# A change to a kernel

A Trainium2 kernel in raw Bass. Each change is traced through the code before it is run; then its result is given, and at the end why.

## The inputs

From the reference program:

~~~python
D_MODEL = 1024
BATCH = 1
SEQ = 128
DEPTH = 2
DEC_BATCH = 1
DEC_SEQ = 512
PAST_LEN = 128
GRID_W = 64
HEAD_DIM = 64
MLA_HEADS = 6
MLA_Q_LORA = 256
MLA_KV_LORA = 128
MLA_NOPE = 64
MLA_ROPE = 32
MLA_V = 64
NA_HEADS = 4
NA_WIN_ROWS = 8
NA_WIN_COLS = 16
GQA_HEADS = 6
GQA_KV_HEADS = 2
MIX_W = MLA_HEADS * MLA_V + NA_HEADS * HEAD_DIM + GQA_HEADS * HEAD_DIM
D_FF = -(-8 * D_MODEL // (3 * 256)) * 256
ROPE_THETA = 10000.0
Q_BLOCK = 128
EPS = 1e-6
NEG_INF = -1e30
OFF_CKV = MLA_Q_LORA
OFF_KROPE = OFF_CKV + MLA_KV_LORA
OFF_NA = OFF_KROPE + MLA_ROPE
OFF_GQA = OFF_NA + 3 * NA_HEADS * HEAD_DIM
OFF_GK = OFF_GQA + GQA_HEADS * HEAD_DIM
OFF_GV = OFF_GK + GQA_KV_HEADS * HEAD_DIM
IN_COLS = OFF_GV + GQA_KV_HEADS * HEAD_DIM
kernel_name = 'hybrid_mla_natten_gqa_diffusion_step'
~~~

The reference program's inputs, by name, type and shape:

~~~text
x_prompt: float32 [1, 128, 1024]
x_sample: float32 [1, 512, 1024]
cache_mla_ckv: float32 [1, 2, 128, 128]
cache_mla_krope: float32 [1, 2, 128, 32]
cache_na_k: float32 [1, 2, 128, 4, 64]
cache_na_v: float32 [1, 2, 128, 4, 64]
cache_gqa_k: float32 [1, 2, 128, 2, 64]
cache_gqa_v: float32 [1, 2, 128, 2, 64]
c: float32 [1, 1024]
c_ctx: float32 [1024]
w_ada: float32 [2, 1024, 6144]
b_ada: float32 [2, 6144]
norm_mix_g: float32 [2, 1024]
norm_ffn_g: float32 [2, 1024]
w_in: float32 [2, 1024, 1824]
mla_q_norm_g: float32 [2, 256]
mla_kv_norm_g: float32 [2, 128]
w_q_up: float32 [2, 256, 576]
w_kv_up: float32 [2, 128, 768]
na_rpb: float32 [2, 4, 15, 31]
gqa_q_norm_g: float32 [2, 64]
gqa_k_norm_g: float32 [2, 64]
w_out: float32 [2, 1024, 1024]
w_gate: float32 [2, 1024, 2816]
w_up: float32 [2, 1024, 2816]
w_down: float32 [2, 2816, 1024]
final_norm_g: float32 [1024]
~~~

## The kernel

This version passes the check below. Parts that the changes do not touch are left out, as marked.

~~~python
from contextlib import ExitStack
import concourse.bass as bass
from concourse import mybir
F32 = mybir.dt.float32
F32R = mybir.dt.float32r
ALU = mybir.AluOpType
ACT = mybir.ActivationFunctionType
AX = mybir.AxisListType
P = 128
DM = 1024
KD = DM // P
LAT, CTX, T = 512, 128, 640
HALF = T // 2
NT = T // P
DEPTH = 2
EPS = 1e-6
GRID_W, ROWS = 64, 8
OFF_CKV, OFF_KR, OFF_G = 256, 384, 416
G_K = OFF_G + 384
G_V = OFF_G + 512
OFF_NA = G_V + 128
# ... lines 22 to 28 left out
NADA = 48
ADA1 = 16
RING1, RING2 = 8, 3
BY_PE = 10
FIRST = list(range(BY_PE, ADA1))
GATE = list(range(40, NADA))
REST = list(range(ADA1, GATE[0]))
REST_AT = [0, 0, 5, 10, 15, 20, 24]
NEXT = list(range(ADA1)) + GATE
THREE = (3, 5, 7, 10)
AHEAD = [NEXT[2 * b - 2 + sum(t < b for t in THREE):2 * b + sum(t <= b for t in THREE)] if b else [] for b in range(FB)]
ORDER = [list(range(BY_PE, NADA)), NEXT + REST]
# ... lines 41 to 86 left out
def schedule():
# ... lines 88 to 119 left out
    for t in range(NT):
        extra[2 * (25 + 2 * t)].append(("G1", t))
        extra[2 * (26 + 2 * t)].append(("G2", t))
    for t in range(4):
        for j in range(4):
            extra[2 * (28 + 4 * t + j)].append(("GR", t, j))
# ... lines 126 to 138 left out
            order.append(("TP", k // 10 - 1))
        order += extra[2 * n]
        if 0 <= k < len(trans):
            order.append(trans[k])
        if prompt:
            order.append(("OF", k // 10 - 1))
        order += extra[2 * n + 1]
    order += [("OL", NP - 1), ("OP", NP - 1)]
    return order
SCHED = schedule()
HEAD0 = [("M",) + s for s in prep_steps(0)]
MISC = [s[1:] for s in HEAD0 + SCHED if s[0] == "M"]
MISC_AT = {s: n for n, s in enumerate(MISC)}
NM = len(MISC)
# ... lines 153 to 159 stand in the diff
    return {"Qa": 4, "Qb": 5}.get(what, 7) if g == 0 else 7
def latent_bank(e):
    return {0: 1, 1: 3, 2: 6, 3: 1}[e]
def query_bank(n):
    return 1 + 2 * (n % 2)
def kind_of_pair(pair):
    return HEADS[2 * pair][0]
def v_at(pair):
    return pair if pair < 2 else pair - 3
def last_t_of(g):
    return T_AT[("T", g, 4)]
def build(nc, a, out):
    ctx = ExitStack()
    with ctx:
        def sem(name):
            return ctx.enter_context(nc.semaphore(name))
        def sb(name, shape, dt=F32, scope=ctx):
            return scope.enter_context(nc.sbuf_tensor(name, shape, dt))
        x = sb("x", [P, KD, T])
        s0 = ExitStack()
        pT3 = sb("pT3", [P, 2, 512], F32R, s0)
        still = sb("still", [P, 512], F32R, s0)
        s0.close()
        ada_w = sb("ada_w", [P, 2, DM])
        mod = sb("mod", [P, DEPTH, NADA, 2])
        coef = sb("coef", [P, 2, KD, 2])
        s16 = ExitStack()
        junk_f = sb("junk_f", [P, 2 * T], mybir.dt.bfloat16, s16)
        s16.close()
        rstd = sb("rstd", [P, T])
# ... lines 190 to 193 left out
        b_ada = sb("b_ada", [P, DEPTH, NADA])
        norm_g = sb("norm_g", [P, DEPTH, 2, KD])
        fin_g = sb("fin_g", [P, KD])
        qn_g = sb("qn_g", [P, DEPTH, 2])
        s15 = ExitStack()
        silu_f = sb("silu_f", [P, 2, DM], F32, s15)
        s15.close()
# ... lines 201 to 208 left out
        rope = sb("rope", [P, 4, 2, 96])
# ... lines 210 to 216 left out
        s1 = ExitStack()
# ... lines 218 to 223 left out
        s1.close()
        s7 = ExitStack()
        ada_n = sb("ada_n", [P, BY_PE // 2, KD, 2 * P], F32, s7)
        s7.close()
        s12 = ExitStack()
        hT_f = sb("hT_f", [P, KD, 2, T], F32, s12)
        s12.close()
        hT = sb("hT", [P, KD, 2, T], F32R)
        s13 = ExitStack()
        hS1 = sb("hS1", [P, 4, 4, HALF], F32R, s13)
        hS2 = sb("hS2", [P, 4, 4, HALF], F32R, s13)
        act2 = sb("act2", [P, 2, 2, T], F32R, s13)
        wlo = sb("wlo", [P, 14, 512], F32R, s13)
        whi = sb("whi", [P, 14, 512], F32R, s13)
        dlo = sb("dlo", [P, 2, DM], F32R, s13)
        dhi = sb("dhi", [P, 2, DM], F32R, s13)
        s13.close()
        s14 = ExitStack()
        hS1_f = sb("hS1_f", [P, 4, 4, HALF], F32, s14)
        h_all = sb("h_all", [P, 4, 4, HALF], F32, s14)
        sb("pad_act2", [P, 2, 2, T], F32, s14)
        wraw = sb("wraw", [P, 14, 512], F32, s14)
        sb("pad_whi", [P, 14, 512], F32, s14)
        draw = sb("draw", [P, 2, DM], F32, s14)
        s14.close()
        s2 = ExitStack()
        tn = sb("tn", [P, 2, T], F32, s2)
        hf = sb("hf", [P, 2, T], F32, s2)
        sq = sb("sq", [P, 2, T], F32, s2)
        ada_w1 = sb("ada_w1", [P, RING1 - RING2, DM], F32, s2)
        sb("pad_z", [P, NT * IN_COLS - 6 * T - (RING1 - RING2) * DM], F32, s2)
        silu_c = sb("silu_c", [P, 2, DM], F32, s2)
        s2.close()
        s9 = ExitStack()
        sb("pad_s", [P, 4 * T], F32, s9)
        sq4 = sb("sq4", [P, 4, T], F32, s9)
        s9.close()
        s3 = ExitStack()
        sb("pad_a", [P, 6 * T], F32, s3)
        wo_raw = sb("wo_raw", [P, 2, KD, P], F32, s3)
        wo = sb("wo", [P, 2, 2, KD, P], F32R, s3)
        s3.close()
# ... lines 266 to 268 left out
        s4 = ExitStack()
# ... lines 270 to 273 left out
        ada_wq = sb("ada_wq", [P, RING2 - 2, DM], F32, s4)
        s4.close()
# ... lines 276 to 292 left out
        cond_in = sem("cond_in")
# ... lines 294 to 302 left out
        ada_done = sem("ada_done")
# ... lines 304 to 338 left out
        g_norm = sem("g_norm")
        g_roped = sem("g_roped")
# ... lines 341 to 360 left out
        pT_hi = sem("pT_hi")
        pT_ready = sem("pT_ready")
# ... lines 363 to 398 left out
        dots = sem("dots")
# ... lines 400 to 411 left out
            v = V[:, pair % 2, q, t0:t0 + n, :]
            return bass.AP(tensor=v.tensor, offset=v.offset, ap=[list(v.ap[0]), [192, n], [128, 2], [1, 64]])
        def v_sources(g, q):
            kind, h = HEADS[g]
            pair = g // 2
            res = []
            for slot in range(2):
                c0 = NA_V + 64 * (h + slot) if kind == "na" else G_V + 64 * ((h + slot) // 3)
                cc = 64 * (h + slot) if kind == "na" else 64 * ((h + slot) // 3)
                cache = vc_na if kind == "na" else vc_g
                d0 = 128 * slot
                res.append((V[:, pair % 2, q, 0:NT, d0:d0 + 64], z[:, 0:NT, c0:c0 + 64], V[:, pair % 2, 0, 0:NT, d0:d0 + 64]))
                res.append((V[:, pair % 2, q, 5, d0:d0 + 64], cache[:, cc:cc + 64], V[:, pair % 2, 0, 5, d0:d0 + 64]))
            return res
        def ring_of(l, t):
            if l and t not in REST:
                return 2, NEXT.index(t)
            if t >= GATE[0]:
                return 2, t - GATE[0]
            return (RING2, t - ADA1) if t in REST else (RING1, t - BY_PE)
        def ada_slot(l, t):
            ring, n = ring_of(l, t)
            slot = n % ring
            if slot < 2:
                where = ada_w[:, slot]
            elif slot < RING2:
                where = ada_wq[:, slot - 2]
            else:
                where = ada_w1[:, slot - RING2]
            return where, ada_in[slot], 16 * (len(slot_users(l, t)) + 1), dot_at(l, t)
        def dot_at(l, t):
            return l * len(ORDER[0]) + ORDER[l].index(t)
        def slot_users(l, t):
            slot = ring_of(l, t)[1] % ring_of(l, t)[0]
            tiles = [(m, u) for m in range(l + 1) for u in ORDER[m]][:dot_at(l, t)]
            return [(m, u) for m, u in tiles if ring_of(m, u)[1] % ring_of(m, u)[0] == slot]
        def pT_at(n, q, c0, c1):
            return pT3[:, q, c0:c1] if n % 3 == 2 else pT[:, n % 3, q, c0:c1]
        def in_flight(u, lag):
            return ([u - lag] if u >= lag else []) + (list(range(UNITS - lag, UNITS)) if u == UNITS - 1 else [])
        def reciprocals(ve, l, u):
            for w in in_flight(u, 2):
                ve.wait_ge(exp_done, l * UNITS + w + 1)
                ve.reciprocal(rinv[:, w:w + 1], rsum[:, w:w + 1]).then_inc(rinv_ready, 1)
        def window(eng, l, h):
            v = a["rpb"][l, h, :]
            src = bass.AP(tensor=v.tensor, offset=v.offset, ap=[[15, 16], [1, 8], [1, WIN]])
            eng.dma_start(win[:, 0:WIN], src).then_inc(win_in if h else win_first, 16)
        def norm_unit(po, l, u):
            g, i = u // 5, u % 5
            kind = HEADS[g][0]
            if i == 4:
                t = probs_p[:, g % 4, :]
# ... lines 465 to 480 left out
        def first_piece(hf_):
            return rstd[:, hf_ * HALF:(hf_ + 1) * HALF]
# ... lines 483 to 486 left out
        def _(sp):
            def quarters(l, m, b, after):
                src = a["gate_q" if m == 0 else "up_q"][l, b]
# ... lines 490 to 493 left out
                sp.dma_start(wraw[:, s + A11:s + S2 + 1], src[0].unsqueeze(1).broadcast_to([P, 3, 512])).then_inc(quarter_in[m], 16)
                if after is not None:
                    sp.wait_ge(product_ps[m], after + 6)
                sp.dma_start(wraw[:, s + S1:s + A22 + 1], src[3].unsqueeze(1).broadcast_to([P, 2, 512])).then_inc(quarter_in[m], 16)
# ... lines 498 to 500 left out
            def ada_load(l, t):
                dst, arrived, _, _ = ada_slot(l, t)
                before = slot_users(l, t)
                if before:
                    m, u = before[-1]
                    sp.wait_ge(dots, 2 * dot_at(m, u) + 2)
                sp.dma_start(dst, a["w_adaT"][l, t * P:(t + 1) * P, :]).then_inc(arrived, 16)
# ... lines 508 to 512 left out
            for l in range(DEPTH):
                if l == 0:
# ... lines 515 to 521 left out
                    sp.dma_start(silu_c[:], a["cond"].unsqueeze(0).broadcast_to([P, 2, DM])).then_inc(cond_in, 16)
                    ada_load(0, FIRST[0])
                    ada_load(0, FIRST[1])
                    x_load(0)
                    ada_n_load(1)
                    ada_load(0, FIRST[2])
                    x_load(1)
                    ada_load(0, FIRST[3])
                    ada_n_load(2)
                    ada_load(0, FIRST[4])
# ... lines 532 to 534 left out
                    ada_load(0, FIRST[5])
# ... lines 536 to 542 left out
                if l:
                    sp.wait_ge(y_ps, l * XD)
                    sp.wait_ge(silu_done, 2)
                    sp.dma_start(silu_c[:], silu_f[:]).then_inc(cond_in, 16)
                    sp.wait_ge(dots, 2 * dot_at(l, NEXT[-1]) + 2)
                    sp.wait_ge(cond_in, 48)
# ... lines 549 to 557 left out
                for c in range(1, IC):
# ... lines 559 to 562 left out
                    for t in REST[REST_AT[c]:REST_AT[c + 1]]:
                        ada_load(l, t)
                sp.wait_ge(wq_ready, l + 1)
                sp.wait_ge(dots, 2 * dot_at(l, REST[-1]) + 2)
                sp.dma_start(wkv_raw[:], a["w_kv_up"][l]).then_inc(wkv_in, 16)
                tile = NT - 1
                sp.wait_ge(z_done, l * IC * NT + IC * NT)
                window(sp, l, 0)
                for name, c0, w in (("o_kr", OFF_KR, 32), ("o_nak", NA_K, 256), ("o_nav", NA_V, 256), ("o_gv", G_V, P)):
                    sp.dma_start(out[name][l], z[:, tile, c0:c0 + w]).then_inc(kv_out, 16)
                sp.wait_ge(c_norm, l * NT + NT)
                sp.dma_start(out["o_ckv"][l], z[:, tile, OFF_CKV:OFF_KR]).then_inc(norm_out, 16)
                for s in SCHED:
                    if s == ("G2", NT - 1):
                        sp.wait_ge(g_norm, l * NT + NT)
# ... lines 578 to 606 stand in the diff
                        ada_load(l + 1, t)
                ahead(1, False)
                sp.wait_ge(gu_ps, l * 8 + 8)
                quarters(l, 1, 1, None)
                for b in range(1, FB):
                    n = l * QB + b - 1
                    sp.wait_ge(y_ps, l * XD + KD + KD * b)
                    down_load(l, b)
                    ahead(b, True)
                    if b + 1 < FB:
                        quarters(l, 0, b + 1, 7 * n)
                        quarters(l, 1, b + 1, 7 * n)
                        ahead(b + 1, False)
            for k in range(KD):
# ... lines 621 to 623 left out
            sp.wait_ge(kv_out, DEPTH * 64)
            sp.wait_ge(norm_out, DEPTH * 32)
        @block.tensor
        def _(pe):
# ... lines 628 to 637 left out
            def spread_rstd(n):
                pe.wait_ge(rstd5_ready, n + 1)
                for t in range(NT):
                    m = pe.matmul(ps[:, 6 + t // 4, (t % 4) * P:(t % 4 + 1) * P], rstd5[:, t:t + 1].broadcast_to([P, P]), ident[:],
# ... lines 642 to 646 left out
            def end_norm(n):
                pe.wait_ge(acc_pool, n // 2 * (POOLED - 1))
                pe.wait_ge(x_done, n // 2 * XD - 2)
                token_sums(n, rstd, True, False)
# ... lines 651 to 656 left out
                if n < 2 * DEPTH:
# ... lines 658 to 662 left out
            prev7 = [None]
            def take7(l):
                done, per_layer, n = prev7[0]
                pe.wait_ge(done, l * per_layer + n)
            def misc_step(l, what, g):
# ... lines 668 to 677 left out
                if what in ("Qa", "Qb"):
                    if kind == "mla" and g == 4:
                        pe.wait_ge(q_roped, 8 * l + 8)
                    if kind == "gqa" and what == "Qa" and h == 0:
                        pe.wait_ge(g_roped, l * 4 + 4)
                        settled(pe, passed_pe)
                if what == "Qa" or (what == "Ka" and kind != "mla") or what in ("Qb", "QKb"):
                    ts_ = range(4) if what in ("Qa", "Ka") else [4]
                    for t in ts_:
                        o0 = (t % 4) * P
                        if kind == "mla":
                            m = pe.transpose(ps[0:96, 7, o0:o0 + P], qm[:, t, h * 96:(h + 1) * 96], ident[:])
                            if what == "QKb" and h < 2:
                                m = pe.transpose(ps[0:96, 7, P:2 * P], z[:, t, OFF_KR - 64:OFF_G], ident[:])
                        else:
                            qc = (NA_Q if kind == "na" else OFF_G) + 64 * h
                            kc = NA_K + 64 * h if kind == "na" else G_K + 64 * (h // 3)
                            c0 = kc if what == "Ka" else qc
                            if kind == "gqa" and what == "Ka" and h == 0 and t == 0:
                                pe.wait_ge(g_roped, l * 4 + 4)
                                pe.wait_ge(g_norm, l * NT + NT)
# ... lines 699 to 710 left out
                elif what == "Kpe":
                    for t in range(4):
                        m = pe.transpose(ps[0:96, bank, t * P:(t + 1) * P], z[:, t, OFF_KR - 64:OFF_G], ident[:])
                else:
                    tiles = [0, 1, 2, 3] if what == "Va" else [4, 5]
                    for n, t in enumerate(tiles):
# ... lines 717 to 721 left out
                if bank == 7:
                    prev7[0] = (misc_done, NM, MISC_AT[(what, g)] + 1)
# ... lines 724 to 758 left out
            for l in range(DEPTH):
                if l == 0:
# ... lines 761 to 764 left out
                    token_sums(0, rstd, True, True).then_inc(ss_done, 1)
# ... lines 766 to 773 left out
                for c in range(IC):
                    pe.wait_ge(wi_ready, l * IC + c + 1)
                    if c == 0:
                        for k in range(KD):
                            pe.wait_ge(h_ready, l * 2 * KD + k + 1)
                            for t in range(NT):
                                m = split_mm(ps[:, t, 0:ICW], hT[:, k, 0, t * P:(t + 1) * P], hT[:, k, 1, t * P:(t + 1) * P],
                                             wi[:, 0, 0, k, :], wi[:, 0, 1, k, :], k == 0, k == KD - 1)
                                if k == KD - 1:
                                    m.then_inc(z_ps, 1)
                        continue
                    for t in range(NT):
                        n = c * NT + t
                        if n >= 6:
                            pe.wait_ge(z_done, l * IC * NT + n - 5)
                        for k in range(KD):
                            m = split_mm(ps[:, n % 6, 0:ICW], hT[:, k, 0, t * P:(t + 1) * P], hT[:, k, 1, t * P:(t + 1) * P],
# ... lines 791 to 797 stand in the diff
                for e in range(3):
                    latents(l, e)
                pe.wait_ge(still_set, l + 1)
                keep_busy(2, 6)
                pending = []
                def flush(keep):
                    while len(pending) > keep:
                        pending.pop(0)()
                for s in SCHED:
                    if s[0] == "S":
                        _, g, i = s
                        kind = HEADS[g][0]
                        u, gb, kb = S_AT[s], g % 2, key_slot(g)[0]
                        if g == 4 and i == 0:
# ... lines 812 to 844 left out
                    elif s[0] == "T":
# ... lines 846 to 865 left out
                        def pv(g=g, mt=mt, n=n, a0=a0, a1=a1):
                            pair, slot = g // 2, g % 2
                            if slot == 0 and mt == 0:
# ... lines 869 to 879 left out
                            lh, ll = (V[:, pair % 2, q, vt, 64 * slot:64 * slot + P] for q in range(2))
                            m = split_mm(ps[:, 6, c0:c1], lh, ll, pT_at(n, 0, c0, c1), pT_at(n, 1, c0, c1),
                                         slot == 0 and mt == 0, False)
                            m.then_inc(pv_done, 1)
                        pending.append(pv)
                    elif s[0] == "TP":
# ... lines 886 to 889 left out
                        for slot in range(2):
                            m = pe.transpose(ps[:, 4 + n % 2, slot * P:(slot + 1) * P], probs_p[:, (2 * pair + slot) % 4, :], ident[:])
                        m.then_inc(pT_ps, 1)
                        flush(1)
                        def pvp(pair=pair, n=n):
                            pe.wait_ge(pT_ready, l * TS + n + 1)
                            take7(l)
                            for slot in range(2):
                                lh, ll = (V[:, pair % 2, q, 4, 64 * slot:64 * slot + P] for q in range(2))
                                c0, c1 = slot * P, (slot + 1) * P
                                m = split_mm(ps[:, 7, 0:P], lh, ll, pT_at(n, 0, c0, c1), pT_at(n, 1, c0, c1),
                                             slot == 0, slot == 1)
                            m.then_inc(pv_done, 1)
                            prev7[0] = (o_ready, 2 * NP, 2 * pair + 2)
# ... lines 904 to 935 left out
                token_sums(n, rstd, True, False)
# ... lines 937 to 971 left out
                def products(m, n):
                    for i, (bank, slot, name, start) in enumerate(PRODUCTS):
# ... lines 974 to 984 left out
                        for k in range(4):
                            cols = slice(k * P, (k + 1) * P)
                            i_ = split_mm(ps[:, 4 * m + bank, 0:HALF], whi[:, 7 * m + slot, cols], wlo[:, 7 * m + slot, cols],
# ... lines 988 to 1055 left out
        def _(sc):
# ... lines 1057 to 1072 left out
            def rms(n):
                sc.wait_ge(ss_done, n + 1)
                sums = ps[:, NORM_BANK[n], 0:2 * NT].rearrange("p (t a) -> p t a", a=2)[:, :, 0]
                sc.activation(rms5[:], sums, ACT.Sqrt, scale=1.0 / DM, bias=eps[:]).then_inc(rms_ready, 1)
# ... lines 1077 to 1174 left out
            for l in range(DEPTH):
                if l == 0:
# ... lines 1177 to 1181 left out
                    sc.wait_ge(cond_in, 16)
# ... lines 1183 to 1202 left out
                    for dst, src in ((rope, a["rope"]), (mask, a["mask"])):
# ... lines 1204 to 1208 left out
                def g_square(t, squares):
                    if t:
                        sc.wait_ge(gstat, l * NT + t)
                    sc.activation(squares, z[:, t, OFF_G:G_V], ACT.Square).then_inc(gsq, 1)
# ... lines 1213 to 1217 left out
                for c in range(IC):
# ... lines 1219 to 1232 left out
                    if c == 3:
                        sc.wait_ge(z_done, l * IC * NT + 2 * NT)
                        for t in range(NT):
                            sc.activation(rstd[:, 0:256], z[:, t, 0:256], ACT.Square, accum_out=stat[:, t, 0:1]).then_inc(act_own, 1)
                            sc.wait_ge(act_own, l * 2 * NT + 2 * t + 1)
                            i = sc.activation(rstd[:, 0:P], z[:, t, OFF_CKV:OFF_KR], ACT.Square, accum_out=stat[:, t, 1:2])
# ... lines 1239 to 1241 left out
                        for t in range(NT):
                            g_square(t, rstd[:, 0:512])
# ... lines 1244 to 1301 left out
                for o in range(1, KD):
# ... lines 1303 to 1307 left out
                    if o == 1 and l + 1 < DEPTH:
                        sc.wait_ge(cond_in, 32)
                        sc.activation(silu_f[:], silu_f[:], ACT.Silu).then_inc(silu_done, 1)
# ... lines 1311 to 1400 left out
                if l + 1 < DEPTH:
# ... lines 1402 to 1407 left out
        def _(ve):
# ... lines 1409 to 1412 left out
            def ada(l, t):
                w, arrived, count, n = ada_slot(l, t)
                ve.wait_ge(arrived, count)
                for q in range(2):
                    own = 2 * n + q
                    if l == 0 or t in REST:
                        banks = ps[:, 6:8, :] if t in REST else ps[:, 0:2, :]
                        junk, after, c = banks.rearrange("p a b -> p (a b)"), own, silu_c if t < GATE[0] else silu_f
                    else:
                        junk, after, c = junk_f[:, 0:DM], own, silu_f
                    if after:
                        ve.wait_ge(dots, after)
                    i = ve.scalar_tensor_tensor(out=junk, in0=w, scalar=1.0, in1=c[:, q], op0=ALU.mult,
                                                op1=ALU.mult, accum_out=mod[:, l, t, q:q + 1])
                    i.then_inc(dots, 1)
            def ada_bias(l, t0, t1):
                ve.wait_ge(dots, 2 * dot_at(l, t1 - 1) + 2)
                ve.tensor_tensor(mod[:, l, t0:t1, :], mod[:, l, t0:t1, :],
                                 b_ada[:, l, t0:t1].unsqueeze(2).broadcast_to([P, t1 - t0, 2]), ALU.add).then_inc(ada_done, 1)
            def coefs(l, nrm):
                t0 = 24 * nrm + 8
                ve.wait_ge(ada_done, 2 * l + nrm + 1)
                ve.scalar_tensor_tensor(out=coef[:, nrm], in0=mod[:, l, t0:t0 + KD, :], scalar=1.0,
                                        in1=norm_g[:, l, nrm, :].unsqueeze(2).broadcast_to([P, KD, 2]),
                                        op0=ALU.add, op1=ALU.mult).then_inc(coef_done, 1)
            def add_square(l, k):
                ve.wait_ge(sq_ready, (2 * l + 1) * KD + k + 1)
                if k == 1:
                    ve.tensor_tensor(rstd[:], sq[:, 0], sq[:, 1], ALU.add).then_inc(acc_dve, 1)
                elif k >= 2:
                    ve.wait_ge(acc_dve, l * (KD - 2) + k - 1)
                    ve.tensor_tensor(rstd[:], rstd[:], sq[:, k % 2], ALU.add).then_inc(acc_dve, 1)
# ... lines 1445 to 1548 left out
            for l in range(DEPTH):
                if l == 0:
                    ve.wait_ge(silu_done, 1)
                    for n, t in enumerate(FIRST):
                        if n == 5:
                            inverse(2 * l)
                            wi_split(l, 0)
                        ada(l, t)
                        for k in {2: (1, 2, 3), 3: (4, 5, 6, 7)}.get(n, ()):
                            ve.wait_ge(sq_ready, k + 1)
                            if k == 1:
                                ve.tensor_tensor(rstd[:], sq[:, 0], sq[:, 1], ALU.add).then_inc(acc_first, 1)
                            else:
                                ve.wait_ge(acc_first, k - 1)
                                ve.tensor_tensor(rstd[:], rstd[:], sq[:, k % 2], ALU.add).then_inc(acc_first, 1)
                else:
                    inverse(2 * l)
                def g_sum(t, squares):
                    ve.wait_ge(gsq, l * NT + t + 1)
                    ve.tensor_reduce(stat[:, t, 2:10], squares.rearrange("p (h d) -> p h d", h=8), AX.X, ALU.add).then_inc(gstat, 1)
# ... lines 1569 to 1577 stand in the diff
                        ve.wait_ge(cstat_rms, 2 * l + 2)
                        ve.reciprocal(stat[:, :, 2:10], stat[:, :, 2:10]).then_inc(cstat, 1)
                        ve.wait_ge(cstat, 2 * l + 2)
                    ve.tensor_tensor(zg, zg, stat[:, t, 2:10].unsqueeze(2).broadcast_to([P, 8, 64]), ALU.mult).then_inc(dve_own, 1)
                def g_gain(t):
                    ve.wait_ge(dve_own, l * NT + t + 1)
                    ve.tensor_tensor(z[:, t, OFF_G:G_V], z[:, t, OFF_G:G_V], g8[:], ALU.mult).then_inc(g_norm, 1)
                if l == 0:
                    ve.wait_ge(const_in, 16 * 5)
                    ve.wait_ge(ada_n_ps, BY_PE // 2)
                    ve.tensor_tensor(mod[:, 0, 0:BY_PE, :], ps[:, 3, 0:2 * BY_PE].rearrange("p (t q) -> p t q", q=2),
                                     b_ada[:, 0, 0:BY_PE].unsqueeze(2).broadcast_to([P, BY_PE, 2]), ALU.add)
                    ada_bias(l, BY_PE, ADA1)
                    coefs(l, 0)
                modulated(l, 0)
                for c in range(1, IC):
                    wi_split(l, c)
                    if c == IC - 1:
# ... lines 1596 to 1598 left out
                        for t in range(NT):
                            g_sum(t, rstd[:, 0:512])
                        g_mean()
                    if l and c == 2:
                        ve.wait_ge(cond_in, 48)
                    for t in REST[REST_AT[c]:REST_AT[c + 1]]:
                        ada(l, t)
                    if c == 4:
                        ve.wait_ge(wqk_hi, 3 * l + 1)
                        lo(wq[:, :, 1, :], wq_raw[:], wq[:, :, 0, :]).then_inc(wq_ready, 1)
                ve.wait_ge(cstat_rms, 2 * l + 1)
                ve.reciprocal(stat[:, :, 0:2], stat[:, :, 0:2]).then_inc(cstat, 1)
                ve.wait_ge(cstat, 2 * l + 1)
                ve.wait_ge(small_in, (l + 1) * 160)
                for t in range(NT):
# ... lines 1614 to 1624 stand in the diff
                cached_keys(l, 0)
                for what, g in MISC[:3]:
                    misc_lo_part(l, what, g)
                for s in SCHED:
                    if s[0] == "S":
                        _, g, i = s
                        kind = HEADS[g][0]
                        u = S_AT[s]
                        bk = 2 * (u % 2)
                        ve.wait_ge(s_ready, l * UNITS + u + 1)
                        if kind == "na" and i < 4:
                            w = (NA_M[i][1] - NA_M[i][0] + 2) * P
                            ve.wait_ge(bias_ready, l * 16 + 4 * g + i + 1)
                            ve.tensor_tensor_reduce(out=ps[:, bk, 0:w], in0=ps[:, bk, 0:w],
                                                    in1=bias_h[:, g % 2, UNIT_OFF[i]:UNIT_OFF[i] + w], scale=-1.0, scalar=HUGE,
                                                    op0=ALU.add, op1=ALU.min, accum_out=negmax[:, u:u + 1]).then_inc(max_ready, 1)
                        else:
                            src = ps[:, bk, 0:P] if i == 4 else ps[:, bk:bk + 2, 0:HALF]
# ... lines 1643 to 1648 stand in the diff
                            c0, c1 = 0, 2 * P
                        else:
                            a0, a1 = na_range(s[2]) if HEADS[s[1]][0] == "na" else (0, 3)
                            c0, c1 = a0 * P, (a1 + 1) * P
                        ve.wait_ge(pT_hi, l * TS + n + 1)
                        lo(pT_at(n, 1, c0, c1), ps[:, 4 + n % 2, c0:c1], pT_at(n, 0, c0, c1)).then_inc(pT_ready, 1)
                    elif s[0] in ("OL", "OP"):
                        o = PAIR_TILE[s[1]]
                        part, bank, c0, c1 = (0, 6, 0, LAT) if s[0] == "OL" else (1, 7, LAT, T)
                        ve.wait_ge(o_hi, l * 2 * NP + 2 * s[1] + part + 1)
                        lo(hT[:, o, 1, c0:c1], ps[:, bank, 0:c1 - c0], hT[:, o, 0, c0:c1]).then_inc(o_ready, 1)
                    elif s[0] == "CL" or s[0] == "CT":
                        latents_lo(l, s[1])
                    elif s[0] == "C":
                        cached_keys(l, s[1])
                    elif s[0] == "M":
                        misc_lo_part(l, *s[1:])
                    elif s[0] == "WO":
                        wo_split(0)
                    elif s[0] == "WK":
                        ve.wait_ge(wqk_hi, 3 * l + 3)
                        lo(wkv[:, 1], wkv_raw[:], wkv[:, 0])
                        lo(ckvT[:, 1, LAT:640], kc_mla[:], ckvT[:, 0, LAT:640]).then_inc(wkv_ready, 1)
                    elif s[0] == "V":
                        g = s[1]
                        ve.wait_ge(v_hi, l * NV + v_at(g // 2) + 1)
# ... lines 1675 to 1683 stand in the diff
                    if o == 1 and l == 0:
                        ve.wait_ge(silu_done, 2)
                        ada(l, GATE[0])
                    if o >= 1:
                        residual(l, l * XD + o, o - 1, 2 + 2 * ((o - 1) % 3), 2)
                    if o >= 4:
                        add_square(l, o - 3)
                    if o >= 1 and l == 0:
                        ada(l, GATE[o])
                def first_lo(e):
                    ve.wait_ge(first_hi, 3 * l + e + 1)
                    g = (slice(7, 11), slice(11, 14), slice(S4, S4 + 1))[e]
                    lo(wlo[:, g], wraw[:, g], whi[:, g]).then_inc(first_ready, 1)
                first_lo(0)
                ve.wait_ge(dots, 2 * dot_at(l, NADA - 1) + 2)
                ve.tensor_tensor(mod[:, l, GATE[0]:NADA, :], mod[:, l, GATE[0]:NADA, :],
                                 b_ada[:, l, GATE[0]:NADA].unsqueeze(2).broadcast_to([P, KD, 2]), ALU.add)
# ... lines 1701 to 1813 left out
                def ahead(b, i):
                    if l + 1 < DEPTH:
# ... lines 1816 to 1854 left out
                if l + 1 < DEPTH:
                    ada_bias(l + 1, 0, ADA1)
                    coefs(l + 1, 0)
                    wi_split(l + 1, 0)
            inverse(2 * DEPTH)
            ve.wait_ge(rstd_ready, 2 * DEPTH + 1)
# ... lines 1861 to 1864 left out
        def _(po):
            def rotate_step(j, own, n, d, view, cos, sin, tmp):
                w = d // 4
                halves = view.rearrange("p h (a b w) -> p h a b w", a=2, b=2)
                s4 = sin.rearrange("p (a b w) -> p a b w", a=2, b=2)
                t4 = tmp.rearrange("p h (a b w) -> p h a b w", a=2, b=2)
                if j < 2:
                    return po.tensor_tensor(t4[:, :, :, j, :], halves[:, :, :, 1 - j, :],
                                            s4[:, :, j, :].unsqueeze(1).broadcast_to([P, n, 2, w]), ALU.mult).then_inc(pool_own, 1)
                if j == 2:
                    po.wait_ge(pool_own, own + 2)
                    return po.tensor_tensor(view, view, cos.unsqueeze(1).broadcast_to([P, n, d]), ALU.mult).then_inc(pool_own, 1)
                po.wait_ge(pool_own, own + 3)
                return po.tensor_tensor(view, view, tmp, ALU.add)
            def rotate(*turn):
                for j in range(4):
                    i = rotate_step(j, *turn)
                return i
            OWN = 3 * 12
            po.memset(ones[:], 1.0).then_inc(ones_set, 1)
            po.memset(eps[:], EPS).then_inc(ones_set, 1)
            def add_squares(l):
                for k in range(1, POOLED):
                    po.wait_ge(sq_ready, (2 * l + 2) * KD + k + 1)
                    if k == 1:
                        po.tensor_tensor(rstd[:], sq4[:, 0], sq4[:, 1], ALU.add).then_inc(acc_pool, 1)
                    else:
                        po.wait_ge(acc_pool, l * (POOLED - 1) + k - 1)
                        po.tensor_tensor(rstd[:], rstd[:], sq4[:, k % 4], ALU.add).then_inc(acc_pool, 1)
# ... lines 1894 to 1907 stand in the diff
                              0.0).then_inc(vz_done, 1)
                po.wait_ge(z_done, l * IC * NT + 2 * NT)
                for t in range(4):
                    if t:
                        po.wait_ge(q_roped, l * 8 + t)
                    rotate(l * OWN + 3 * t, 1, 32, z[:, t, OFF_KR:OFF_G].unsqueeze(1), rope[:, t, 0, 64:96], rope[:, t, 1, 64:96],
                           rstd[:, LAT:LAT + 32].unsqueeze(1)).then_inc(q_roped, 1)
                po.wait_ge(wi_ready, l * IC + IC)
                settled(po, passed_po)
# ... lines 1917 to 1925 stand in the diff
                po.memset(bass.AP(tensor=z0.tensor, offset=z0.offset, ap=[list(z0.ap[0]), [BIAS_COLS, 2],
                                                                          [ZERO_OFF[1] - ZERO_OFF[0], 2], [1, P]]), 0.0)
                value_zeros(0)
                for s in SCHED:
                    if s[0] == "BM":
                        h = s[1]
                        if h:
                            po.wait_ge(win_in, 16 * (3 * l + h))
                        else:
                            po.wait_ge(win_first, 16 * l + 16)
                        if h >= 2:
                            po.wait_ge(max_ready, l * UNITS + 5 * (h - 1))
                        for n in range(4):
                            m0, m1 = NA_M[n]
                            cols = (m1 - m0 + 1) * 16
                            kc0 = 16 * (m0 - n) + 16
                            w = win[:]
                            src = bass.AP(tensor=w.tensor, offset=w.offset + WIN - 1 - 15 * kc0,
                                          ap=[list(w.ap[0]), [-15, cols], [-1, ROWS]])
                            c0, b0 = NA_OFF[n], BIAS_OFF[n]
                            po.tensor_tensor(bias_h[:, h % 2, b0:b0 + cols * ROWS].rearrange("p (c r) -> p c r", r=ROWS), src,
                                             mask[:, c0 // ROWS:c0 // ROWS + cols].unsqueeze(2).broadcast_to([P, cols, ROWS]),
                                             ALU.add).then_inc(bias_ready, 1)
                        if h + 1 < 4:
                            po.wait_ge(bias_ready, l * 16 + 4 * h + 4)
                            window(po, l, h + 1)
                    elif s[0] == "QR":
                        t = s[1]
                        po.wait_ge(qm_done, l * 2 * NT + 2 * t + 2)
# ... lines 1955 to 1961 stand in the diff
                            norm_unit(po, l, u)
# ... lines 1963 to 1969 stand in the diff
                            if t:
                                po.wait_ge(g_roped, l * 4 + t)
                        i = rotate_step(j, *g_turn(t, ztmp[:]))
                        if j == 3:
                            i.then_inc(g_roped, 1)
                def sums(m, b):
                    n = l * QB + b - 1
                    src = a["gate_q" if m == 0 else "up_q"][l, b]
                    po.wait_ge(quarter_in[m], 48 * n + 48)
                    po.dma_start(wraw[:, 7 * m + S3:7 * m + S1 + 1], src[2].unsqueeze(1).broadcast_to([P, 3, 512]),
                                 accum_op=ALU.add).then_inc(sum_in[m], 16)
                    po.wait_ge(sum_in[m], 32 * n + 16)
                    po.dma_start(wraw[:, 7 * m + S2], src[3], accum_op=ALU.add).then_inc(sum_in[m], 16)
                    po.wait_ge(sum_in[m], 32 * n + 32)
# ... lines 1984 to 1992 left out
def constants():
# ... lines 1994 to 2004 left out
    rope = np.stack([np.concatenate([cg, cm], 1), np.concatenate([sg, sm], 1)], 1).reshape(4, P, 2, 96)
    rope = np.ascontiguousarray(rope.transpose(1, 0, 2, 3)).astype(np.float32)
    parts = []
    for n in range(4):
# ... lines 2009 to 2012 left out
        parts.append(np.where((k >= start) & (k < start + 16), 0.0, -1e30))
    mask = np.concatenate(parts, 1).astype(np.float32)
    return rope, mask, np.eye(P, dtype=np.float32)
def kernel(**inputs):
# ... lines 2017 to 2020 left out
    rope, mask, ident = constants()
    xs = g["x_sample"][0].reshape(ROWS, GRID_W, DM).transpose(1, 0, 2).reshape(LAT, DM)
    rpb = np.pad(g["na_rpb"].transpose(0, 1, 3, 2), ((0, 0), (0, 0), (16, 16), (0, 0)))
    rpb = rpb.reshape(DEPTH, 4, 63 * 15)[:, :, ::-1]
    w_in = np.concatenate([g["w_in"][:, :, :416], g["w_in"][:, :, 1184:], g["w_in"][:, :, 416:1184]], 2)
    feat = lambda v: v.reshape(*v.shape[:-1], -1, P)
    def quarters(w):
        w = w.reshape(DEPTH, 2, 4, P, FB, 2, P).transpose(0, 4, 5, 1, 3, 2, 6)
        return w.reshape(DEPTH, FB, 4, P, 4 * P)
    arrays = {
        "gate_q": quarters(g["w_gate"]), "up_q": quarters(g["w_up"]),
        "x": np.concatenate([xs, g["x_prompt"][0]], 0).T,
        "cond": np.stack([g["c"][0], g["c_ctx"]]),
# ... lines 2034 to 2041 left out
        "rope": rope, "mask": mask, "ident": ident,
# ... lines 2043 to 2046 left out
        "na_v": g["cache_na_v"][0].reshape(DEPTH, P, 256),
        "g_v": g["cache_gqa_v"][0].reshape(DEPTH, P, P),
# ... lines 2049 to 2052 left out
    outs = {"o_y": (DM, T), "o_ckv": (DEPTH, P, P), "o_kr": (DEPTH, P, 32), "o_nak": (DEPTH, P, 256),
            "o_nav": (DEPTH, P, 256), "o_gk": (DEPTH, P, P), "o_gv": (DEPTH, P, P)}
# ... lines 2055 to 2061 left out
    ys = y[:LAT].reshape(GRID_W, ROWS, DM).transpose(1, 0, 2).reshape(1, LAT, DM)
    return (np.ascontiguousarray(y[LAT:])[None], np.ascontiguousarray(ys),
            r["out_o_ckv"][None], r["out_o_kr"][None], r["out_o_nak"].reshape(1, DEPTH, P, 4, 64),
            r["out_o_nav"].reshape(1, DEPTH, P, 4, 64), r["out_o_gk"].reshape(1, DEPTH, P, 2, 64),
            r["out_o_gv"].reshape(1, DEPTH, P, 2, 64))
~~~

## The check

Each version is built for the chip and then run in the instruction-level simulator with its race detector on. The run must end, and the outputs must be finite and agree with the reference within bounds. A version can fail by a data race, a semaphore race, a deadlock, NaN or inf, wrong values, a read of memory that it has not written, or a refusal by the build. The simulator fills memory that was never written with NaN and refuses most reads of bytes that still belong to an earlier tile.

## Change 1, to the kernel above

~~~diff
--- before.py
+++ after.py
@@ -153,7 +153,7 @@
 T_AT = {s: n for n, s in enumerate([s for s in SCHED if s[0] in ("T", "TP")])}
 S_AT = {s: n for n, s in enumerate([s for s in SCHED if s[0] == "S"])}
 NV = 5
-LATE_G = 3
+BIAS_AT = 12
 def misc_bank(what, g):
     if g == 4:
         return 3 if what in ("Ka", "Kpe") else 7
@@ -578,29 +578,30 @@
                         sp.dma_start(out["o_gk"][l], z[:, tile, G_K:G_V]).then_inc(norm_out, 16)
                 sp.wait_ge(misc_done, l * NM + NM)
                 sp.wait_ge(v_ready, l * NV + NV)
+                if l + 1 < DEPTH:
+                    sp.dma_start(silu_f[:], a["cond"].unsqueeze(0).broadcast_to([P, 2, DM])).then_inc(cond_in, 16)
+                    for t in GATE[:2]:
+                        ada_load(l, t)
                 sp.wait_ge(kv_out, l * 64 + 64)
                 sp.wait_ge(norm_out, l * 32 + 32)
+                gate, up = a["gate_q"][l, 0], a["up_q"][l, 0]
                 for o in range(KD):
                     if o >= 2:
                         sp.wait_ge(wo_ready, l * KD + o - 1)
                     sp.dma_start(wo_raw[:, o % 2], a["w_out"][l, :, o * P:(o + 1) * P]
                                  .rearrange("(k p) n -> p k n", p=P)).then_inc(wo_in[o % 2], 16)
-                    if o == 1:
+                    if o >= 2 and l + 1 < DEPTH:
+                        ada_load(l, GATE[o])
+                    if o == 3:
                         sp.wait_ge(o_ready, l * 2 * NP + 2 * NP)
-                        if l + 1 < DEPTH:
-                            sp.dma_start(silu_f[:], a["cond"].unsqueeze(0).broadcast_to([P, 2, DM])).then_inc(cond_in, 16)
-                            for t in GATE[:2]:
-                                ada_load(l, t)
-                    if o == 3:
-                        gate, up = a["gate_q"][l, 0], a["up_q"][l, 0]
                         sp.dma_start(wraw[:, 7:11], gate.rearrange("q p n -> p q n")).then_inc(first_in[0], 16)
+                    elif o == 4:
                         sp.dma_start(wraw[:, 11:14], up[0:3].rearrange("q p n -> p q n")).then_inc(first_in[1], 16)
                         sp.dma_start(wraw[:, S4], up[3]).then_inc(first_in[2], 16)
+                    elif o == 5:
                         quarters(l, 0, 1, None)
+                    elif o == 6:
                         down_load(l, 0)
-                    if l == 0 and o >= 3:
-                        for t in GATE[2:4] if o == 3 else GATE[o:o + 1]:
-                            ada_load(l, t)
                 def ahead(b, third):
                     tiles = AHEAD[b] if l + 1 < DEPTH else []
                     for t in tiles[2:] if third else tiles[:2]:
@@ -791,7 +792,7 @@
                                          wi[:, c % 2, 0, k, :], wi[:, c % 2, 1, k, :], k == 0, k == KD - 1)
                         m.then_inc(z_ps, 1)
                 pe.wait_ge(z_done, l * IC * NT + IC * NT)
-                prev7[0] = (ada_done, 2, 2)
+                prev7[0] = (dots, 0, 2 * dot_at(l, REST[-1]) + 2)
                 for what, g in MISC[:3]:
                     misc_step(l, what, g)
                 pe.wait_ge(c_norm, l * NT + NT)
@@ -1569,9 +1570,6 @@
                 def g_mean():
                     ve.wait_ge(gstat, l * NT + NT)
                     ve.tensor_scalar(stat[:, :, 2:10], stat[:, :, 2:10], 1.0 / 64, EPS, ALU.mult, ALU.add).then_inc(cstat_ms, 1)
-                def g_scale(t):
-                    g_divide(t)
-                    g_gain(t)
                 def g_divide(t):
                     zg = z[:, t, OFF_G:G_V].rearrange("p (h d) -> p h d", h=8)
                     if t == 0:
@@ -1614,11 +1612,6 @@
                     ve.tensor_scalar(z[:, t, 0:256], z[:, t, 0:256], stat[:, t, 0:1], None, ALU.mult)
                     ve.scalar_tensor_tensor(out=z[:, t, OFF_CKV:OFF_KR], in0=z[:, t, OFF_CKV:OFF_KR],
                                             scalar=stat[:, t, 1:2], in1=kv_g[:], op0=ALU.mult, op1=ALU.mult).then_inc(c_norm, 1)
-                if l:
-                    for t in range(NT):
-                        g_scale(t)
-                ada_bias(l, ADA1, GATE[0])
-                coefs(l, 1)
                 def wo_split(o):
                     ve.wait_ge(wo_hi, l * KD + o + 1)
                     lo(wo[:, o % 2, 1], wo_raw[:, o % 2], wo[:, o % 2, 0]).then_inc(wo_ready, 1)
@@ -1643,6 +1636,9 @@
                             ve.tensor_reduce(negmax[:, u:u + 1], src, AX.XY if len(src.shape) == 3 else AX.X, ALU.max,
                                              negate=True).then_inc(max_ready, 1)
                         reciprocals(ve, l, u)
+                        if u == BIAS_AT:
+                            ada_bias(l, ADA1, GATE[0])
+                            coefs(l, 1)
                     elif s[0] in ("T", "TP"):
                         n = T_AT[s]
                         if s[0] == "TP":
@@ -1675,9 +1671,9 @@
                         for dst, src, hi in v_sources(g, 1):
                             i = lo(dst, src, hi)
                         i.then_inc(v_ready, 1)
-                    elif s[0] == "G1" and l == 0:
+                    elif s[0] == "G1":
                         g_divide(s[1])
-                    elif s[0] == "G2" and l == 0:
+                    elif s[0] == "G2":
                         g_gain(s[1])
                 for o in range(1, KD):
                     wo_split(o)
@@ -1894,14 +1890,8 @@
             po.wait_ge(table_in, 32)
             for l in range(DEPTH):
                 def g_turn(t, turn):
-                    return (l * OWN + (24 if l == 0 or t >= LATE_G else 12) + 3 * t, 8, 64, z[:, t, OFF_G:G_V].rearrange("p (h d) -> p h d", h=8),
+                    return (l * OWN + 24 + 3 * t, 8, 64, z[:, t, OFF_G:G_V].rearrange("p (h d) -> p h d", h=8),
                             rope[:, t, 0, 0:64], rope[:, t, 1, 0:64], turn.rearrange("p (h d) -> p h d", h=8))
-                def g_rotate(t, turn):
-                    po.wait_ge(g_norm, l * NT + t + 1)
-                    if t:
-                        po.wait_ge(g_roped, l * 4 + t)
-                    rotate(*g_turn(t, turn)).then_inc(g_roped, 1)
-                    po.wait_ge(g_roped, l * 4 + t + 1)
                 def value_zeros(half):
                     zeros = V[:, half, 0, 0, 64:P].bitcast(F32)
                     po.memset(bass.AP(tensor=zeros.tensor, offset=zeros.offset, ap=[list(zeros.ap[0]), [192, 12], [1, 64]]),
@@ -1917,9 +1907,6 @@
                 po.memset(K[:, :, 1, :].bitcast(F32), 0.0).then_inc(key_zeros, 1)
                 po.wait_ge(dots, 2 * dot_at(l, REST[-1]) + 2)
                 po.memset(still[:].bitcast(F32), 0.0).then_inc(still_set, 1)
-                if l:
-                    for t in range(LATE_G):
-                        g_rotate(t, rstd[:, 0:512])
                 po.wait_ge(z_done, l * IC * NT + IC * NT)
                 settled(po, passed_po)
                 z0 = bias_h[:, 0, ZERO_OFF[0]:ZERO_OFF[0] + P]
@@ -1955,7 +1942,7 @@
                         po.wait_ge(q_roped, l * 8 + 4 + t)
                         view = qm[:, t, :].rearrange("p (h d) -> p h d", h=6)[:, :, 64:96]
                         tmp = rstd[:, 0:192].rearrange("p (h d) -> p h d", h=6)
-                        rotate(l * OWN + 12 + (3 * LATE_G if l else 0) + 3 * t, 6, 32, view, rope[:, t, 0, 64:96], rope[:, t, 1, 64:96],
+                        rotate(l * OWN + 12 + 3 * t, 6, 32, view, rope[:, t, 0, 64:96], rope[:, t, 1, 64:96],
                                tmp).then_inc(q_roped, 1)
                     elif s[0] == "S":
                         for u in in_flight(S_AT[s], 2):
@@ -1963,7 +1950,7 @@
                     elif s[0] == "QU" and s[1] == 9:
                         po.wait_ge(qm_ps, l * 2 * NT + 2 * NT)
                         value_zeros(1)
-                    elif s[0] == "GR" and s[1] >= (0 if l == 0 else LATE_G):
+                    elif s[0] == "GR":
                         _, t, j = s
                         if j == 0:
                             po.wait_ge(g_norm, l * NT + t + 1)
~~~

### Trace

1. Hunks in order.
   - `LATE_G` is removed and `BIAS_AT = 12` added.
   - SP: the `silu_f` load and `GATE[:2]` loads move ahead of the `wo_raw` loop. `GATE[2..7]` load one per `o`. The `o_ready` wait moves from `o == 1` to `o == 3`. The `wraw`, quarter and down loads spread over `o` = 3 to 6.
   - PE: `prev7[0]` changes from `ada_done` to `dots`.
   - VE: `g_scale` and its layer-1 loop go. `ada_bias(l, 16, 40)` and `coefs(l, 1)` move to `u == 12`. G1 and G2 run in both layers.
   - Pool: `g_rotate` and its layer-1 loop go, the `pool_own` bases are simplified, and GR runs for every `t` in both layers.

2. PE bank 7. `take7` waits `done >= l * per_layer + n`, with `per_layer` now 0.
   - Layer 0: `dot_at(0, 39)` = 29, so the wait is 60.
   - Layer 1: `len(ORDER[0])` = 38, and tile 39 is entry 47 of `NEXT + REST` (24 + 24). So `dot_at` = 85 and the wait is 172.
   - These are exactly the last REST dots, which use `ps[:, 6:8, :]` as junk. Only VE increments `dots`, and the DVE queue is strict FIFO by the Trainium skill's PSUM page. The moved `ada_bias` touches only `mod` and `b_ada`, so nothing on bank 7 is lost with `ada_done`.

3. Is another fact lost with `ada_done`? In layer 1 it used to imply that `c_norm` and `g_scale` had run. The first three misc steps come after the full `z_done` wait, and `c_norm` is waited before latents. Gqa transposes wait `g_roped >= l*4+4`, and K also waits `g_norm >= l*NT+NT`. The needed facts have their own waits.

4. `ada_bias` at unit 12. The new lines sit in the S branch after `reciprocals`, and `S_AT` gives 12 once per layer.
   - `ada_done` goes 1 (tiles 10 to 15), 2 (16 to 39), 3 (next layer's 0 to 15), 4.
   - `coefs(0,0)` waits 1, `coefs(0,1)` waits 2, `coefs(1,0)` waits 3 and `coefs(1,1)` waits 4, all in VE program order.
   - `ada_bias` first waits `dots` for tile 39, so the accumulators have landed.
   - `mod` of tiles 16 to 39 feeds the residual and second norm, which come after SCHED. The move is late enough for the inputs and early enough for the consumers.

5. VE G1 and G2 in layer 1. `g_divide(0)` waits `cstat_rms >= 2l+2` = 4, inverts `stat[:, :, 2:10]`, then waits `cstat >= 4`. The other `cstat` increment, to 3, comes before SCHED, so the order matches layer 0. `g_divide(t)` makes `dve_own` reach `l*NT+t+1`, which `g_gain(t)` awaits. `G1` for t is put at 2*(25+2t) and `G2` at 2*(26+2t): t = 0 at 50 and 52, t = 4 at 66 and 68. The columns `OFF_G:G_V` are disjoint from the Kpe columns and the value columns. The order holds in both layers.

6. Pool counts. Each rotation increments `pool_own` three times (j = 0, 1, 2); four KR, four QR and four GR make 36 = `OWN`. Bases in layer 1: KR 36+3t, QR 48+3t, GR 60+3t. The last GR starts at 69 and its final wait is 72. The removed layer-1 turns were the sole reason for the `3 * LATE_G` offset. Layer 1 now has layer 0's sequence, whose bases were 12 and 24 already, so QR before GR is the same SCHED order.

7. Does GR in layer 1 lose a wait on its scratch? The old early turns used `rstd[:, 0:512]` after `g_norm`; GR uses `ztmp`. GR(t, j=0) waits `g_norm >= l*NT+t+1` and, for t > 0, `g_roped >= l*4+t`, which closes reuse of `ztmp` between turns. QR still writes `rstd[:, 0:192]`, behind `qm_done`; those values are made after the latent normalization, itself after `g_sum` on VE. PE's final `g_roped` is 8 in layer 1, and four turns supply it. No deadlock appears, since GR needs only VE's earlier G steps.

8. GATE loads on SP. Tiles 40 upward use ring 2, thus `ada_w[:, 0]` and `ada_w[:, 1]`, which lie outside a closed scope.
   - `GATE[0]` and `GATE[1]` wait for the dots of the last REST users of these slots, all before SCHED ends.
   - At `o == 2`, SP issues `wo_raw` and then waits for the dots of `GATE[0]`. VE runs that at its `o == 1`, after `wo_split(1)`, whose raw tile was issued already, and after `silu_done >= 2`, which needs only the early `cond_in` 32.
   - At `o == 3` it waits for `GATE[1]`, also VE `o == 1`, after `residual(0)`. At `o == 4` it waits for `GATE[2]` from VE `o == 2`, whose load and wo tile precede. At `o == 7` it waits for `GATE[5]` from VE `o == 5`.
   - SP is always ahead of what VE needs, so no cycle closes.

9. `wraw` versus attention storage. `wraw` starts 12800 floats into the region shared with `z` and later buffers. The `o_ready >= l*2*NP + 2*NP` wait at `o == 3` precedes its first load, `wraw[:, 7:11]`, and also the quarter and down loads at 5 and 6. What loses the wait is `wo_raw` at `o == 2`, which reuses slot 0 behind `wo_ready >= l*KD+1`; those bytes already held `o == 0`. `first_in[0..2]` keep their separate increments, and the VE consumers follow the wo loop. The move leaves no uncovered write here.

10. `silu_f` is the sharp spot. It was loaded after `o_ready`, and now after `misc_done >= l*NM+NM` and `v_ready >= l*NV+NV`. It occupies 2048 floats of the closed scope `s15`, so it overlays the tensors declared next. Are these still live while pairs remain? Their declarations are left out. Per-layer constants and cache tiles (gains, cached K and V) would be finished once all misc steps and values are done, and these two waits fit that. A per-unit buffer such as `negmax` would not be finished. The persistent `rope` follows the missing lines and is loaded only once, so the overlay must end before it. The printed lines show no buffer in that range that is used later, so this remains an open risk.

11. Later use of `silu_f`: ScalarE's Silu at `o == 1` waits `cond_in` 32, and VE uses it after `silu_done` 2. Layer 1's copy into `silu_c` waits for that, and the loads after it for the NEXT dots. `cond_in` counts stay 16, 32, 48, each awaited before the next DMA is issued, so no partial count can stand in for another.

12. Weighing: counts, bases, rings and wait chains come out in both layers. The riskiest new access is the early `silu_f` DMA, closed as far as shown by the `misc_done` and `v_ready` waits; if its overlay is live later, a data race would come first. The forecast is a pass.

Verdict before the run: it passes the check (chance of passing: 75 in 100).

### Result

The version failed with a data race.

~~~text
RaceCondition: Single-core race (core 0)
WRITE(ada_w) without proper synchronization with prior op READ(pT3) which is DVE instruction #487, but this WRITE is only synchronized with DVE instructions through #484. The current op is SDMA packets on HWDGE queue of SP (qSPDynamicHW) engines 0,1,2,3,4,5,6,7,8,9,10,11,12,13,14,15 (#65 on engine 0).
Prior Instruction I-11269 : DVE TensorTensor wait:S[pT_hi]>=75 out=[dt.float32r@pT3_set+512:[[1024, 128], [1, 512]]] in=[dt.float32@ps_set+2048:[[4096, 128], [1, 512]], dt.float32@pT3_set:[[1024, 128], [1, 512]]] op=AluOpType.subtract  update:S[pT_ready]++1
Current Instruction I-153 :  SP DMACopy wait:S[dots]>=56 out=[dt.float32@ada_w_set:[[2048, 128], [1, 1024]]] in=[dt.float32@in_w_adaT_set+5242880:[[1024, 128], [1, 1024]]] queue=qSPDynamicHW mode=Copy oob_is_err=True cce_op=AluOpType.bypass single_packet=False ant_dge_precooked=True  update:S[ada_in0]+=16
~~~

## Trying a fix

The message sets the DMA write of `ada_w` against DVE's read of `pT3`. `s0` closes just before `ada_w` is declared, so slot 0 (1024 floats) lies on `pT3`, and half of slot 1 on `still`. The source offset 5242880 / 1024 is row 5120, tile 40, `GATE[0]`. Its `dots` >= 56 covers only tile 37, at `dot_at` 27. DVE's `pT_hi` >= 75 is the low split of T number 74, and 74 % 3 = 2 selects `pT3`. The change moved `GATE[:2]` ahead of the `o_ready` wait; `misc_done` and `v_ready` do not cover the remaining T steps. Both loads need the full `o_ready`, which follows the last products. Placing them at `o == 1` still puts them before `GATE[2]`, as the two-slot ring requires. The early `silu_f` load can stay.

~~~diff
--- before.py
+++ after.py
@@ -581,6 +581,4 @@
                 if l + 1 < DEPTH:
                     sp.dma_start(silu_f[:], a["cond"].unsqueeze(0).broadcast_to([P, 2, DM])).then_inc(cond_in, 16)
-                    for t in GATE[:2]:
-                        ada_load(l, t)
                 sp.wait_ge(kv_out, l * 64 + 64)
                 sp.wait_ge(norm_out, l * 32 + 32)
@@ -591,4 +589,8 @@
                     sp.dma_start(wo_raw[:, o % 2], a["w_out"][l, :, o * P:(o + 1) * P]
                                  .rearrange("(k p) n -> p k n", p=P)).then_inc(wo_in[o % 2], 16)
+                    if o == 1 and l + 1 < DEPTH:
+                        sp.wait_ge(o_ready, l * 2 * NP + 2 * NP)
+                        for t in GATE[:2]:
+                            ada_load(l, t)
                     if o >= 2 and l + 1 < DEPTH:
                         ada_load(l, GATE[o])
~~~

Both slots are now written only after all attention output is split, as in the passing kernel. Load order and `ada_in` counts stay, and `wo_raw` tiles 0 and 1 are issued before the new wait, so VE can reach `GATE[0]` and no cycle closes. The second wait at `o == 3` still serves layer 1. The remaining risk is `silu_f` over undeclared buffers, or a layer-1 fault in the moved rotations; the message names neither. A pass is likely. Chance of passing: 80 in 100.

The patched version passed the check.

The pass shows that placing the `GATE[:2]` loads behind the full `o_ready` is enough, and that layer 0's early `silu_f` load is clean in the simulator; the patched version was not run on a chip. It cures the fault. Layer 0 gives up the overlap of these two loads, and of `wo_raw` tile 2, with the attention tail. Tile 3 and later ones wait for `wo_split(1)` or a later split, which VE issues after that tail in any case. "Both loads need the full `o_ready`" says more than the runs show. The message shows that `GATE[0]` needs a wait that follows the uses of `pT3`, and no smaller wait was tried. For `GATE[1]`, the first half of slot 1 covers all of `still`, and no run tested that load alone.

## Why change 1 failed

The deciding rule is the code's own overlay: a closed scope gives its bytes to the next allocation, so a write to `ada_w` must be ordered after every earlier access to the bytes it shares with the tensors declared in `s0`. Before the change, `o_ready` stood ahead of these loads and gave that order. A chip would be harmed: the Trainium skill's architecture page calls unsynced concurrent access to the same memory a real hazard, and the weights could replace probabilities still to be read.

The trace in hindsight. Step 8 went wrong: it put the ring in "`ada_w[:, 0]` and `ada_w[:, 1]`, which lie outside a closed scope", and checked only earlier ring users and deadlock. Yet `s0.close()` stands directly before `ada_w = sb("ada_w", [P, 2, DM])`, and `pT_at` returns `pT3` for `n % 3 == 2`; both are printed.

Step 9 weighed the moved `o_ready` wait for `wraw` and named `wo_raw` as "What loses the wait". It omitted the `GATE` loads: tiles `GATE[0]` to `GATE[3]` were all issued before that wait. `GATE[2]` and `GATE[3]` still waited for the `dots` of `GATE[0]` and `GATE[1]`, which VE issues after its attention tail; `GATE[0]` and `GATE[1]` waited, beside `misc_done` and `v_ready`, for no `dots` but those of `REST`. Step 12's claim that the wait chains come out is therefore false.

Step 10 called the `silu_f` load "the sharp spot" and left it open. The patched version keeps that load before the attention tail and passed, so the run found no fault there; the declarations that it overlays are in left-out lines, so the printed code alone cannot settle it. The counts of 60, 172 and 72 in steps 2 and 6 hold.

To carry over. When a DMA is moved ahead of a wait, list every tensor sharing its destination bytes, including those in a scope closed just before the allocation, and name a remaining wait that follows every access, read or write, that must come before the DMA.
